# A change to a kernel

A Trainium2 kernel in raw Bass. Each change is traced through the code before it is run; then its result is given, and at the end why.

## The inputs

From the reference program:

~~~python
D_MODEL = 2048
BATCH = 1
SEQ = 512
DEPTH = 1
CHUNK = 64
Q_BLOCK = 128
ROPE_THETA = 10000.0
EPS = 1e-6
MIX_WIDTH = D_MODEL
HEAD_DIM = 128
A_WIDTH = MIX_WIDTH // 2
B_WIDTH = MIX_WIDTH - A_WIDTH
A_HEADS = A_WIDTH // HEAD_DIM
B_HEADS = B_WIDTH // HEAD_DIM
IDX_HEADS = 16
IDX_DIM = 64
TOPK_MAX = 256
SPLITS = (A_WIDTH, A_WIDTH, A_WIDTH, A_WIDTH, IDX_HEADS * IDX_DIM, IDX_DIM, IDX_HEADS,
          B_WIDTH, B_WIDTH, B_WIDTH, B_WIDTH)
N_IN = sum(SPLITS)
DEPTH_2 = 2
SB_HEADS = 8
SB_HEAD_DIM = 128
SB_WIDTH = SB_HEADS * SB_HEAD_DIM
POOL_WINDOWS = (2, 4, 8, 16)
POOL_GROUPS = len(POOL_WINDOWS)
POOL_WIDTH = D_MODEL - SB_WIDTH
POOL_GROUP_DIM = POOL_WIDTH // POOL_GROUPS
MIX_WIDTH_2 = SB_WIDTH + POOL_WIDTH
EVEN_IN = 4 * SB_WIDTH + 2 * POOL_WIDTH
BLOCK_Q = 128
RWKV_HEAD_DIM = 64
RWKV_HEADS = D_MODEL // RWKV_HEAD_DIM
DECAY_LORA = 96
ICLR_LORA = 96
GN_EPS = 64e-5
L2_EPS = 1e-12
LN_EPS = 1e-5
DEEPNORM_ALPHA = (2 * DEPTH_2) ** 0.25
def setup_inputs(seed=0):
    out = dict(first_inputs(seed))
    for name, value in second_inputs(seed + 1).items():
        if name != "x":
            out[name + "_2"] = value
    return out
def setup_inputs(seed=0):
    import zlib
    import numpy as np
    out = dict(_drawn_inputs(seed))
    spreads = {}
    factors = {'ada_b': 4.129,
     'norm_g': 8.0,
     'q_norm_g': 8.0,
     'k_norm_g': 8.0,
     'idx_k_norm_g': 8.0,
     'hgrn_lb_logits': 8.0,
     'hgrn_norm_g': 8.0,
     'ev_pool_scale_2': 4.14,
     'od_w1_2': 8.0,
     'od_w2_2': 8.0,
     'od_a0_2': 8.0,
     'od_k_k_2': 36.091,
     'od_k_a_2': 6.318,
     'od_gn_w_2': 6.85,
     'od_gn_b_2': 25.707}
    for name, (base, spread) in spreads.items():
        noise = np.random.default_rng([zlib.crc32(name.encode()), seed]).standard_normal(out[name].shape)
        drawn = base * np.exp(spread * noise) if base else spread * noise
        out[name] = jnp.asarray(drawn.astype(out[name].dtype))
    for name, factor in factors.items():
        out[name] = (out[name] * factor).astype(out[name].dtype)
    return out
~~~

## The kernel

This version passes the check below. Parts that the changes do not touch are left out, as marked.

~~~python
import math
from contextlib import ExitStack
import numpy as np
import concourse.bass as bass
from concourse import mybir
F32 = mybir.dt.float32
F32R = mybir.dt.float32r
I32 = mybir.dt.int32
ACT = mybir.ActivationFunctionType
ALU = mybir.AluOpType
AX = mybir.AxisListType
P = 128
SEQ = 512
D = 2048
KT = D // P
TB = SEQ // P
LORA = 96
KW_W = 256
SLOTS = 4
SKT = KT // SLOTS
GC = 512
HEADS = 8
HD = 128
IDX_HEADS, IDX_DIM, N_SEL = 16, 64, 128
CH = 64
NCH = SEQ // CH
PAIRS = KT
ADA_GROUPS = 3 * D // GC
RMS_EPS, LN_EPS, GN_EPS, L2_EPS = 1e-6, 1e-5, 64e-5, 1e-12
ALPHA = 4.0 ** 0.25
ATT_SCALE = HD ** -0.5
IDX_SCALE = IDX_DIM ** -0.5
WI_SCALE = IDX_HEADS ** -0.5
NEG = -1e30
INADMISSIBLE = -3.0e38
TAKEN = -3.3e38
G_KW = 0
G_QI = 1
G_ATT = G_QI + 2
G_HG = G_ATT + HEADS
G_OUT1 = G_HG + HEADS
G_EVA = G_OUT1 + 4
G_POOL = G_EVA + HEADS
G_OUT2 = G_POOL + 4
G_LORA = G_OUT2 + 4
G_RW = G_LORA + 1
G_OUT3 = G_RW + 16
GROUPS = G_OUT3 + 4
COLS = {}
_at = 0
for _name, _n in (("c", 16), ("ada_b", 48), ("norm_g", 16), ("qg", 1), ("kg", 1), ("ikg", 1), ("lb0", 8),
                  ("lb1", 8), ("hg", 1), ("pscale", 8), ("mu", 96), ("w0", 16), ("a0", 16), ("k_k", 16),
                  ("k_a", 16), ("r_k", 16), ("gn_w", 16), ("gn_b", 16), ("ln_g", 32), ("ln_b", 32), ("freq", 2)):
    COLS[_name] = _at
    _at += _n
NCOLS = _at
MATS = ("ident", "mean128", "mean64", "swap128", "swap64", "neg_suffix", "neg_ones", "later_only", "later_neg",
        "mean2048", "ones64", "strict64", "incl_each", "lev1", "lev1t", "lev2t", "lev3t", "lev4t", "lev5t", "lev6t")
NMATS = len(MATS)
PI_IN = float(np.nextafter(np.float32(math.pi), np.float32(0)))
def _two_pi_parts():
    a = math.floor(2 * math.pi * 64) / 64
    b = math.floor((2 * math.pi - a) * 2 ** 17) / 2 ** 17
    return a, b, 2 * math.pi - a - b
TWO_PI = _two_pi_parts()
BAND_W = P + 16
ROW_W = [P * (b + 1) for b in range(TB)]
ROW_O = [sum(ROW_W[:b]) for b in range(TB)]
COL_W = [SEQ - P * b for b in range(TB)]
COL_O = [sum(COL_W[:b]) for b in range(TB)]
CAUSAL = sum(ROW_W)
def wait(eng, sem, value):
    if not isinstance(value, int) or value > 0:
        eng.wait_ge(sem, value)
def tile(buf, i):
    return buf[:, bass.ds(i * SEQ, SEQ)]
def build(nc, xT, positions, cols_d, mats_d, causal_i_d, rows_d, band_d, wpool_d, lora_d, lora1_d, kw_d, ada_d, w_d, out):
    ctx = ExitStack()
    with ctx:
        def sb(name, shape, dt=F32):
            return ctx.enter_context(nc.sbuf_tensor(name, shape, dt))
        def sem(name):
            return ctx.enter_context(nc.semaphore(name))
        x1_d = nc.dram_tensor("x1_scratch", (KT, P, SEQ), F32).ap()
        rkvg_d = nc.dram_tensor("rkvg_scratch", (4, KT, P, SEQ), F32).ap()
        at = (nc.sbuf_base + 31) // 32 * 32
        WS = sb("WS", [P, (2 * KT + 4 * SKT) * SEQ])
        WS_AT = at
        def placed(name, shape, offset):
            return nc.alloc_sbuf_tensor_at(name, shape, F32R, offset=WS_AT + 4 * offset)
        XH = placed("XH", [P, KT * SEQ], 0)
        XL = placed("XL", [P, KT * SEQ], KT * SEQ)
        WH = [placed(f"WH{r}", [P, SKT, GC], (2 * KT + SKT * r) * SEQ) for r in range(2)]
        WL = [placed(f"WL{r}", [P, SKT, GC], (2 * KT + SKT * (2 + r)) * SEQ) for r in range(2)]
        X = sb("X", [P, KT * SEQ])
        RAW = [sb(f"RAW{r}", [P, SKT * GC]) for r in range(2)]
        NWK = 18
        WK = sb("WK", [P, NWK * SEQ])
        TBL = sb("TBL", [P, CAUSAL + 4 * SEQ])
        COL = sb("COL", [P, NCOLS])
        MOD = sb("MOD", [P, 48])
        LB = sb("LB", [P, 8])
        OMLB = sb("OMLB", [P, 8])
        MAT = sb("MAT", [P, NMATS * P])
        SMALL = sb("SMALL", [P, 128])
        CI = sb("CI", [P, 3 * P], I32)
        SC = sb("SC", [P, 8])
        OMU = sb("OMU", [P, 6 * KT])
        PJ = ctx.enter_context(nc.psum_tensor("PJ", [P, 4, SEQ], F32))
        AB = ctx.enter_context(nc.psum_tensor("AB", [P, 4, SEQ], F32))
        def mat(name):
            i = MATS.index(name)
            return MAT[:, i * P:(i + 1) * P]
        def col(name, i=0):
            return COL[:, bass.ds(COLS[name] + i, 1)]
        def wk(i, n=1):
            return WK[:, i * SEQ:(i + n) * SEQ]
        MASK = TBL[:, 0:CAUSAL]
        COS = TBL[:, CAUSAL:CAUSAL + SEQ]
        SIN = TBL[:, CAUSAL + SEQ:CAUSAL + 2 * SEQ]
        COSI = TBL[:, CAUSAL + 2 * SEQ:CAUSAL + 3 * SEQ]
        SINI = TBL[:, CAUSAL + 3 * SEQ:CAUSAL + 4 * SEQ]
        RESET = COSI
        BAND = TBL[:, 0:8 * BAND_W]
        WP = TBL[:, 8 * BAND_W:8 * BAND_W + SEQ]
# ... lines 126 to 129 left out
        ada_used = sem("ada_used")
        ada_added = sem("ada_added")
        ones_set = sem("ones_set")
        row_sum = sem("row_sum")
        row_out = sem("row_out")
        row_used = sem("row_used")
        silu_c = sem("silu_c")
        angles = sem("angles")
        x_sq = sem("x_sq")
        x_sq_used = sem("x_sq_used")
        x_sd = sem("x_sd")
        raw_in = [sem(f"raw_in{r}") for r in range(2)]
        wh_ready = sem("wh_ready")
        wl_ready = sem("wl_ready")
        slot_done = sem("slot_done")
        evac_a = sem("evac_a")
        evac_d = sem("evac_d")
        src_ready = sem("src_ready")
        xh_ready = sem("xh_ready")
        xl_ready = sem("xl_ready")
        table_in = sem("table_in")
        band_in = sem("band_in")
        S = {}
        def s(name):
            if name not in S:
                S[name] = sem(name)
            return S[name]
        for name in ("sq", "stat", "sd", "qn", "swapped", "roped", "scores", "masked", "expd", "probs", "pt_t",
                     "pt_a", "pt_d", "pv", "gs"):
            s("at_" + name)
        block = ctx.enter_context(nc.Block())
        ada_sum = lambda b: WS[:, b * SEQ:(b + 1) * SEQ]
        ada_row = lambda b: WS[0:1, (2 + b) * SEQ:(3 + b) * SEQ]
        SILU = SMALL[:, 32:48]
        ADA_PE = SKT - 1
        def ada_pe(pe, cg, b, squares=False):
            wait(pe, row_out, cg - 1)
            for k in range(SLOTS):
                pe.wait_ge(ada_in[k], 16 * cg + 16)
                for j in range(ADA_PE):
                    at = (k * SKT + j) * SEQ
                    m = nc.tensor.matmul(AB[0:1, 2 + b, :], SILU[:, SKT * k + j:SKT * k + j + 1], WK[:, at:at + SEQ],
                                         start=k == 0 and j == 0, stop=False)
                m.then_inc(ada_used, 1)
                if squares:
                    kt = SKT * (cg - 1) + k
                    pe.wait_ge(x_sq, kt + 1)
                    nc.tensor.matmul(AB[:, 0, :], mat("mean2048"), wk(16 + kt % 2), start=kt == 0,
                                     stop=kt == KT - 1).then_inc(x_sq_used, 1)
                if k == 0 and not (isinstance(cg, int) and cg == 0):
                    ada_columns(pe, cg - 1, 1 - b)
            pe.wait_ge(ada_added, SLOTS * cg + SLOTS)
            nc.tensor.matmul(AB[0:1, 2 + b, :], SC[:, 3:4], ada_sum(b), start=False, stop=True).then_inc(row_sum, 1)
        def ada_columns(pe, cg, b):
            pe.wait_ge(row_out, cg + 1)
            for n in range(4):
                m = nc.tensor.matmul(AB[:, 1, bass.ds(4 * cg + n, 1)], ada_row(b)[:, n * P:(n + 1) * P],
                                     mat("ident")[0:1, 0:1], start=True, stop=True)
            m.then_inc(row_used, 1)
        def ada_act(act, cg, b):
            act.wait_ge(row_sum, cg + 1)
            wait(act, row_used, cg - 1)
            nc.scalar.activation(ada_row(b), AB[0:1, 2 + b, :], ACT.Copy).then_inc(row_out, 1)
        def ada_dve(dve, cg, b):
            wait(dve, row_sum, cg - 1)
            for k in range(SLOTS):
                if k:
                    dve.drain()
                dve.wait_ge(ada_in[k], 16 * cg + 16)
                w, c = WK[:, (SKT * k + ADA_PE) * SEQ:SKT * (k + 1) * SEQ], SILU[:, SKT * k + ADA_PE:SKT * (k + 1)]
                if k == 0:
                    nc.vector.tensor_scalar(ada_sum(b), w, c, None, ALU.mult).then_inc(ada_added, 1)
                else:
                    nc.vector.scalar_tensor_tensor(ada_sum(b), w, c, ada_sum(b), ALU.mult,
                                                   ALU.add).then_inc(ada_added, 1)
        def narrow(buf, w):
            return buf[:, 0:SKT * w].rearrange("p (j n) -> p j n", j=SKT)
        def pe_slot(pe, G, k, refill=None, tiles=4, bank=None, width=P):
            bank = PJ if bank is None else bank
# ... lines 209 to 223 left out
        def pe_group(pe, G, steps=None, refill=None, tiles=4, bank=None, ago=0, width=P):
            wait(pe, evac_a, G - ago)
            wait(pe, evac_d, G - ago)
            for k in range(SLOTS):
                pe_slot(pe, G, k, refill, tiles, bank, width)
                if steps is not None:
                    steps(k)
            if steps is not None:
                steps(4)
        def act_split(act, G, k, w=GC):
            g = SLOTS * G + k
            wait(act, raw_in[k % 2], 16 * (2 * G + k // 2 + 1))
            wait(act, slot_done, g - 1)
            nc.scalar.activation(WH[k % 2][:, :, 0:w], narrow(RAW[k % 2], w), ACT.Copy).then_inc(wh_ready, 1)
        def dve_split(dve, G, k, w=GC):
            g = SLOTS * G + k
            wait(dve, wh_ready, g + 1)
            nc.vector.tensor_tensor(WL[k % 2][:, :, 0:w], narrow(RAW[k % 2], w),
                                    WH[k % 2][:, :, 0:w].bitcast(F32), ALU.subtract).then_inc(wl_ready, 1)
        s("lora_scaled")
        def dve_lora_split(dve, G, k):
            raw = narrow(RAW[k % 2], 4 * LORA)
            wait(dve, raw_in[k % 2], 16 * (2 * G + k // 2 + 1))
            for m in range(2):
                at = COLS["mu"] + KT * m + SKT * k
                nc.vector.tensor_tensor(raw[:, :, (2 + m) * LORA:(3 + m) * LORA], raw[:, :, m * LORA:(m + 1) * LORA],
                                        COL[:, at:at + SKT].unsqueeze(2).to_broadcast([P, SKT, LORA]), ALU.mult)
            dve.drain()
            nc.vector.tensor_tensor(raw[:, :, 0:2 * LORA], raw[:, :, 0:2 * LORA], raw[:, :, 2 * LORA:4 * LORA],
                                    ALU.subtract).then_inc(s("lora_scaled"), 1)
            dve_split(dve, G, k, 4 * LORA)
        def act_kw_split(act, G, k):
            act_split(act, G, k, KW_W)
        def dve_kw_split(dve, G, k):
            dve_split(dve, G, k, KW_W)
        def act_lora_split(act, G, k):
            act.wait_ge(s("lora_scaled"), k + 1)
            act_split(act, G, k, 4 * LORA)
# ... lines 262 to 295 left out
        def act_refill(act, e, src, G, tiles=range(KT)):
            for kt in tiles:
                wait(act, src_ready, KT * e + kt + 1)
                if kt % SKT == 0:
                    wait(act, slot_done, SLOTS * (G - 1) + kt // SKT + 1)
                nc.scalar.activation(tile(XH, kt), src(kt), ACT.Copy).then_inc(xh_ready, 1)
        def dve_refill(dve, e, src, tiles=range(KT)):
            for kt in tiles:
                wait(dve, xh_ready, KT * e + kt + 1)
                nc.vector.tensor_tensor(tile(XL, kt), src(kt), tile(XH, kt).bitcast(F32),
                                        ALU.subtract).then_inc(xl_ready, 1)
        def evac_act_plain(n0, n1, scale0=1.0):
            def f():
                if scale0 != 1.0:
                    nc.scalar.activation(wk(0), PJ[:, 0, :], ACT.Copy, scale=scale0)
                    nc.scalar.activation(wk(1), PJ[:, 1, :], ACT.Copy).then_inc(evac_a, 1)
                else:
                    nc.scalar.activation(WK[:, n0 * SEQ:n1 * SEQ].rearrange("p (b n) -> p b n", n=SEQ),
                                         PJ[:, n0:n1, :], ACT.Copy).then_inc(evac_a, 1)
            return f
        def evac_dve_plain(n0, n1):
            def f():
                nc.vector.tensor_copy(WK[:, n0 * SEQ:n1 * SEQ].rearrange("p (b n) -> p b n", n=SEQ),
                                      PJ[:, n0:n1, :]).then_inc(evac_d, 1)
            return f
        def transpose_blocks(dst, src):
            for t in range(TB):
                m = nc.tensor.transpose(dst[:, t * P:(t + 1) * P], src[:, t * P:(t + 1) * P], mat("ident"))
            return m
        def att_pe(pe, h, k):
            if k == 0:
                wait(pe, s("at_sq"), h + 1)
                wait(pe, s("mix_done"), h)
                for j in range(2):
                    nc.tensor.matmul(AB[:, j, :], mat("mean128"), wk(4 + j), start=True, stop=True)
                transpose_blocks(AB[:, 2, :], wk(2)).then_inc(s("at_stat"), 1)
            elif k == 1:
                wait(pe, s("at_qn"), h + 1)
                for j in range(2):
                    m = nc.tensor.matmul(AB[:, j, :], mat("swap128"), wk(j), start=True, stop=True)
                m.then_inc(s("at_swapped"), 1)
            elif k == 2:
                wait(pe, s("at_roped"), h + 1)
                for b in range(TB):
                    m = nc.tensor.matmul(AB[:, b, 0:ROW_W[b]], wk(4)[:, b * P:(b + 1) * P], wk(5)[:, 0:ROW_W[b]],
                                         start=True, stop=True)
                m.then_inc(s("at_scores"), 1)
            elif k == 3:
                wait(pe, s("at_probs"), h + 1)
                for b in range(TB):
                    for kb in range(b + 1):
                        m = nc.tensor.transpose(AB[:, kb, b * P:(b + 1) * P],
                                                WK[:, 10 * SEQ + ROW_O[b] + kb * P:10 * SEQ + ROW_O[b] + (kb + 1) * P],
                                                mat("ident"))
                m.then_inc(s("at_pt_t"), 1)
            else:
                wait(pe, s("at_pt_a"), h + 1)
                wait(pe, s("at_pt_d"), h + 1)
                for kb in range(TB):
                    m = nc.tensor.matmul(AB[:, 0, kb * P:SEQ], wk(9)[:, kb * P:(kb + 1) * P],
                                         wk(13 + kb)[:, kb * P:SEQ], start=kb == 0, stop=kb == TB - 1)
                m.then_inc(s("at_pv"), 1)
        def att_act(act, h, k):
            if k == 0:
                wait(act, s("at_stat"), h + 1)
                nc.scalar.activation(wk(6, 2).rearrange("p (b n) -> p b n", n=SEQ), AB[:, 0:2, :], ACT.Sqrt,
                                     bias=SC[:, 0:1]).then_inc(s("at_sd"), 1)
            elif k == 2:
                wait(act, s("at_masked"), h + 1)
                for b in range(TB):
                    a = WK[:, 10 * SEQ + ROW_O[b]:10 * SEQ + ROW_O[b] + ROW_W[b]]
                    m = nc.scalar.activation(a, a, ACT.Exp, bias=SMALL[:, b:b + 1], scale=ATT_SCALE,
                                             accum_out=SMALL[:, 4 + b:5 + b])
                m.then_inc(s("at_expd"), 1)
            elif k == 3:
                wait(act, s("at_pt_t"), h + 1)
                nc.scalar.activation(wk(13), AB[:, 0, :], ACT.Copy)
                nc.scalar.activation(wk(14)[:, P:SEQ], AB[:, 1, P:SEQ], ACT.Copy).then_inc(s("at_pt_a"), 1)
        def att_act_pre(act, h, G):
            nc.scalar.drain()
            nc.scalar.activation(wk(4, 2), wk(0, 2), ACT.Square).then_inc(s("at_sq"), 1)
            wait(act, evac_d, G + 1)
            wait(act, s("mix_done"), h)
            nc.scalar.activation(wk(8), wk(3), ACT.Silu).then_inc(s("at_gs"), 1)
        def att_dve(dve, h, k):
            if k == 0:
                wait(dve, s("at_stat"), h + 1)
                nc.vector.tensor_copy(wk(9), AB[:, 2, :])
                wait(dve, s("at_sd"), h + 1)
                nc.vector.reciprocal(wk(6, 2), wk(6, 2))
                dve.drain()
                nc.vector.scalar_tensor_tensor(wk(0), wk(0), col("qg"), wk(6), ALU.mult, ALU.mult)
                nc.vector.scalar_tensor_tensor(wk(1), wk(1), col("kg"), wk(7), ALU.mult,
                                               ALU.mult).then_inc(s("at_qn"), 1)
            elif k == 1:
                wait(dve, s("at_swapped"), h + 1)
                for j in range(2):
                    nc.vector.tensor_tensor(wk(6 + j), AB[:, j, :], SIN, ALU.mult)
                    nc.vector.tensor_tensor(wk(j), wk(j), COS, ALU.mult)
                dve.drain()
                nc.vector.tensor_tensor(wk(4, 2), wk(0, 2), wk(6, 2), ALU.add).then_inc(s("at_roped"), 1)
            elif k == 2:
                wait(dve, s("at_scores"), h + 1)
                for b in range(TB):
                    nc.vector.tensor_tensor(WK[:, 10 * SEQ + ROW_O[b]:10 * SEQ + ROW_O[b] + ROW_W[b]],
                                            AB[:, b, 0:ROW_W[b]], MASK[:, ROW_O[b]:ROW_O[b] + ROW_W[b]], ALU.add)
                dve.drain()
                for b in range(TB):
                    nc.vector.reduce_max(SMALL[:, 8 + b:9 + b],
                                         WK[:, 10 * SEQ + ROW_O[b]:10 * SEQ + ROW_O[b] + ROW_W[b]], AX.X)
                dve.drain()
                nc.vector.tensor_scalar(SMALL[:, 0:4], SMALL[:, 8:12], -ATT_SCALE, None,
                                        ALU.mult).then_inc(s("at_masked"), 1)
                wait(dve, s("at_expd"), h + 1)
                nc.vector.reciprocal(SMALL[:, 12:16], SMALL[:, 4:8])
                dve.drain()
                for b in range(TB):
                    a = WK[:, 10 * SEQ + ROW_O[b]:10 * SEQ + ROW_O[b] + ROW_W[b]]
                    m = nc.vector.tensor_scalar(a, a, SMALL[:, 12 + b:13 + b], None, ALU.mult)
                m.then_inc(s("at_probs"), 1)
            elif k == 3:
                wait(dve, s("at_pt_t"), h + 1)
                nc.vector.tensor_copy(wk(15)[:, 2 * P:SEQ], AB[:, 2, 2 * P:SEQ])
                nc.vector.tensor_copy(wk(16)[:, 3 * P:SEQ], AB[:, 3, 3 * P:SEQ]).then_inc(s("at_pt_d"), 1)
            else:
                wait(dve, s("at_pv"), h + 1)
                wait(dve, s("at_gs"), h + 1)
                nc.vector.tensor_tensor(tile(X, h), AB[:, 0, :], wk(8), ALU.mult).then_inc(s("mix_done"), 1)
        ix = lambda n: s("ix_" + n)
        for name in ("sq", "stat", "sd", "qn", "swapped", "roped", "key", "logits", "relu", "acc"):
            ix(name)
        def kw_pe(pe, k):
            if k == 0:
                wait(pe, ix("sq"), 1)
                nc.tensor.matmul(AB[:, 0, :], mat("mean64"), wk(4), start=True, stop=True)
                transpose_blocks(AB[:, 1, :], wk(1)).then_inc(ix("stat"), 1)
            elif k == 1:
                wait(pe, ix("qn"), 1)
                nc.tensor.matmul(AB[:, 0, :], mat("swap64"), wk(0), start=True,
                                 stop=True).then_inc(ix("swapped"), 1)
        def kw_act(act, k):
            if k == 0:
                wait(act, ix("stat"), 1)
                nc.scalar.activation(wk(6), AB[:, 0, :], ACT.Sqrt, bias=SC[:, 0:1]).then_inc(ix("sd"), 1)
        def kw_act_pre(act):
            nc.scalar.drain()
            nc.scalar.activation(wk(4), wk(0), ACT.Square).then_inc(ix("sq"), 1)
        def kw_dve(dve, k):
            if k == 0:
                wait(dve, ix("stat"), 1)
                nc.vector.tensor_scalar(wk(17), AB[:, 1, :], WI_SCALE, None, ALU.mult)
                wait(dve, ix("sd"), 1)
                nc.vector.reciprocal(wk(6), wk(6))
                dve.drain()
                nc.vector.scalar_tensor_tensor(wk(0), wk(0), col("ikg"), wk(6), ALU.mult,
                                               ALU.mult).then_inc(ix("qn"), 1)
            elif k == 1:
                wait(dve, ix("swapped"), 1)
                nc.vector.tensor_tensor(wk(6), AB[:, 0, :], SINI, ALU.mult)
                nc.vector.tensor_tensor(wk(8), wk(0), COSI, ALU.mult)
                dve.drain()
                nc.vector.tensor_tensor(wk(9), wk(8), wk(6), ALU.add).then_inc(ix("key"), 1)
        def qi_pe(pe, u, k):
            if k == 0:
# ... lines 460 to 463 left out
                for j in range(4):
                    m = nc.tensor.matmul(AB[:, j, :], mat("swap64"), wk(j), start=True, stop=True)
                m.then_inc(ix("swapped"), 1)
            elif k == 1:
                wait(pe, ix("roped"), u + 1)
                n = 0
                for hh in range(8):
# ... lines 471 to 479 left out
        def qi_act(act, u, k):
            if k == 1:
                for n in range(32):
                    b = n % 4
                    wait(act, ix("logits"), 32 * u + n + 1)
                    wait(act, ix("acc"), 32 * u + n - 1)
                    nc.scalar.activation(wk(13 + n % 2)[:, 0:ROW_W[b]], AB[:, n % 4, 0:ROW_W[b]], ACT.Relu,
                                         scale=IDX_SCALE).then_inc(ix("relu"), 1)
        def qi_dve(dve, u, k):
            if k == 0:
                wait(dve, ix("swapped"), u + 2)
                for j in range(4):
                    nc.vector.tensor_tensor(wk(4 + (j % 4)), AB[:, j, :], SINI, ALU.mult)
                    nc.vector.tensor_tensor(wk(j), wk(j), COSI, ALU.mult)
                dve.drain()
                nc.vector.tensor_tensor(wk(0, 4), wk(0, 4), wk(4, 4), ALU.add).then_inc(ix("roped"), 1)
            elif k == 1:
                for n in range(32):
# ... lines 498 to 515 left out
        def select_rounds(dve, n):
            for r in range(n):
                for b in range(1, TB):
                    a = WK[:, 10 * SEQ + ROW_O[b]:10 * SEQ + ROW_O[b] + ROW_W[b]]
                    nc.vector.max(SMALL[:, 16 + 8 * b:24 + 8 * b], a)
                dve.drain()
                for b in range(1, TB):
                    a = WK[:, 10 * SEQ + ROW_O[b]:10 * SEQ + ROW_O[b] + ROW_W[b]]
                    nc.vector.match_replace(a, SMALL[:, 16 + 8 * b:24 + 8 * b], a, TAKEN)
                dve.drain()
# ... lines 526 to 541 left out
        for name in ("sig", "forget", "logf", "sums", "exps", "scaled", "tok", "v", "kl", "prod", "state", "o",
                     "sq", "ms", "sd"):
            hg(name)
        chunked = lambda a: a.rearrange("p (c n) -> p c n", n=CH)
        halves = lambda a, w: a.rearrange("p (c n) -> p c n", n=w)
        def hg_act_pre(act, h, G):
            nc.scalar.drain()
            wait(act, evac_d, G + 1)
            wait(act, s("mix_done"), HEADS + h)
            nc.scalar.activation(wk(4), wk(0), ACT.Silu)
            nc.scalar.activation(wk(5), wk(3), ACT.Silu)
            nc.scalar.activation(wk(6), wk(1), ACT.Sigmoid).then_inc(hg("sig"), 1)
            wait(act, hg("forget"), h + 1)
            nc.scalar.activation(wk(7), wk(6), ACT.Ln).then_inc(hg("logf"), 1)
        def hg_act_decays(act, h):
            wait(act, hg("sums"), h + 1)
            nc.scalar.activation(wk(12), wk(11), ACT.Exp, scale=-1.0)
            nc.scalar.activation(wk(11), wk(11), ACT.Exp)
            nc.scalar.activation(wk(9), wk(9), ACT.Exp)
            nc.scalar.activation(wk(14), wk(14), ACT.Exp)
            nc.scalar.activation(wk(10), wk(10), ACT.Exp)
            nc.scalar.activation(wk(13), wk(8), ACT.Exp)
            nc.scalar.activation(SMALL[:, 16:24], wk(8)[:, CH - 1:SEQ:CH], ACT.Exp).then_inc(hg("exps"), 1)
        def hg_dve_pre(dve, h):
            wait(dve, hg("sig"), h + 1)
            nc.vector.tensor_scalar(wk(6), wk(6), OMLB[:, bass.ds(h, 1)], LB[:, bass.ds(h, 1)], ALU.mult,
                                    ALU.add).then_inc(hg("forget"), 1)
            dve.drain()
            nc.vector.tensor_scalar(wk(1), wk(6), -1.0, 1.0, ALU.mult, ALU.add)
        def hg_dve_decays(dve, h):
# ... lines 572 to 576 left out
            for w, t in ((CH, 9), (CH // 2, 14)):
                b4, t4 = halves(wk(8), w), halves(wk(t), w)
                mid = b4[:, :, w // 2 - 1:w // 2].to_broadcast([P, SEQ // w, w // 2])
                nc.vector.tensor_tensor(t4[:, :, 0:w // 2], mid, b4[:, :, 0:w // 2], ALU.subtract)
                nc.vector.tensor_tensor(t4[:, :, w // 2:w], b4[:, :, w // 2:w], mid, ALU.subtract)
            b4 = halves(wk(8), CH // 4)
            nc.vector.tensor_tensor(halves(wk(11), CH // 4), b4,
                                    b4[:, :, CH // 8 - 1:CH // 8].to_broadcast([P, 4 * NCH, CH // 4]), ALU.subtract)
            nc.vector.tensor_tensor(chunked(wk(10)), b3[:, :, CH - 1:CH].to_broadcast([P, NCH, CH]), b3,
                                    ALU.subtract).then_inc(hg("sums"), 1)
            wait(dve, hg("exps"), h + 1)
# ... lines 588 to 595 left out
        blocks = lambda a: a.rearrange("p (t n) -> p t n", n=P)
        level_mask = lambda l: CI[:, l * P:(l + 1) * P].unsqueeze(1).to_broadcast([P, TB, P])
        VP = lambda t: WK[:, 15 * SEQ + 2 * P * t:15 * SEQ + 2 * P * (t + 1)]
        ST = lambda c: WK[:, 6 * SEQ + c * P:6 * SEQ + (c + 1) * P]
        def hg_pe(pe, h, k):
            if k == 1:
# ... lines 602 to 605 left out
                for bank, z in ((2, 9), (3, 14)):
                    for t in range(TB):
                        ts = slice(t * P, (t + 1) * P)
                        m = nc.tensor.matmul(AB[:, bank, ts], wk(z)[:, ts], wk(z)[:, ts], start=True, stop=True)
                m.then_inc(hg("tok"), 1)
            elif k == 2:
                wait(pe, hg("v"), h + 1)
                wait(pe, hg("kl"), h + 1)
                for t in range(TB):
                    ts = slice(t * P, (t + 1) * P)
                    nc.tensor.matmul(AB[:, 2, ts], wk(12)[:, ts], wk(11)[:, ts], start=True, stop=True)
                for t in range(TB):
# ... lines 618 to 620 left out
            elif k == 3:
                wait(pe, hg("state"), h + 1)
                for t in range(TB):
                    ts = slice(t * P, (t + 1) * P)
                    nc.tensor.matmul(AB[:, 3, ts], wk(17)[:, ts], wk(9)[:, ts], start=True, stop=True)
                    for c in (2 * t, 2 * t + 1):
                        if c:
                            cs = slice(c * CH, (c + 1) * CH)
                            m = nc.tensor.matmul(AB[:, 3, cs], ST(c), wk(13)[:, cs], start=False,
                                                 stop=True, skip_group_check=True)
                m.then_inc(hg("o"), 1)
            elif k == 4:
                wait(pe, hg("sq"), h + 1)
                nc.tensor.matmul(AB[:, 0, :], mat("mean128"), wk(11), start=True, stop=True).then_inc(hg("ms"), 1)
        def hg_act(act, h, k):
            if k == 0:
# ... lines 637 to 640 left out
            elif k == 3:
                wait(act, hg("o"), h + 1)
                nc.scalar.activation(wk(10), AB[:, 3, :], ACT.Copy)
                nc.scalar.activation(wk(11), AB[:, 3, :], ACT.Square).then_inc(hg("sq"), 1)
            elif k == 4:
                wait(act, hg("ms"), h + 1)
                nc.scalar.activation(wk(12), AB[:, 0, :], ACT.Sqrt, bias=SC[:, 0:1]).then_inc(hg("sd"), 1)
        def hg_dve(dve, h, k):
            if k == 0:
                hg_dve_decays(dve, h)
            elif k == 1:
# ... lines 652 to 660 left out
                for half in range(2):
                    rows = slice(half * CH, (half + 1) * CH)
                    m = nc.vector.tensor_copy(
                        WK[rows, 15 * SEQ:17 * SEQ].rearrange("p (t c n) -> p t c n", c=2, n=P)[:, :, half, :],
# ... lines 665 to 677 left out
            elif k == 4:
                wait(dve, hg("sd"), h + 1)
                nc.vector.reciprocal(wk(12), wk(12))
                dve.drain()
                nc.vector.scalar_tensor_tensor(wk(10), wk(10), col("hg"), wk(12), ALU.mult, ALU.mult)
                dve.drain()
                nc.vector.tensor_tensor(tile(X, HEADS + h), wk(10), wk(5), ALU.mult).then_inc(s("mix_done"), 1)
        SUM, RSTD = TBL[:, 0:SEQ], TBL[:, SEQ:2 * SEQ]
        SQR = [TBL[:, (2 + i) * SEQ:(3 + i) * SEQ] for i in range(2)]
        for name in ("in", "added", "stored"):
            s("res_" + name)
        def out_act(act, g, n, gate, bank):
            def f():
                wait(act, s("res_added"), g)
                for j in (2, 3):
                    scale = MOD[:, bass.ds(32 + n + j, 1)] if gate else 1.0
                    m = nc.scalar.activation(wk(14 + j), bank[:, j, :], ACT.Copy, scale=scale)
                m.then_inc(evac_a, 1)
            return f
        def out_dve(dve, g, n, kind, bank, G):
            def f():
# ... lines 699 to 717 left out
                else:
                    dve.drain().then_inc(s("res_added"), 1)
                    for j in range(4):
                        nc.vector.tensor_tensor(SUM, SUM, tile(X, n + j), ALU.add)
                        dve.drain()
            return f
        for name in ("sum", "mean", "xc", "sq", "used", "sd", "scaled", "out"):
            s("ln_" + name)
        def ln_pe(pe, l):
            wait(pe, s("ln_sum"), l + 1)
            nc.tensor.matmul(AB[:, 0, :], mat("mean2048"), SUM, start=True, stop=True).then_inc(s("ln_mean"), 1)
            for kt in range(KT):
                wait(pe, s("ln_sq"), KT * l + kt + 1)
                nc.tensor.matmul(AB[:, 1, :], mat("mean2048"), SQR[kt % 2], start=kt == 0,
                                 stop=kt == KT - 1).then_inc(s("ln_used"), 1)
        def ln_act(act, l):
            for kt in range(KT):
                wait(act, s("ln_xc"), KT * l + kt + 1)
                wait(act, s("ln_used"), KT * l + kt - 1)
                nc.scalar.activation(SQR[kt % 2], tile(X, kt), ACT.Square).then_inc(s("ln_sq"), 1)
            wait(act, s("ln_used"), KT * (l + 1))
            nc.scalar.activation(RSTD, AB[:, 1, :], ACT.Sqrt, bias=SC[:, 1:2]).then_inc(s("ln_sd"), 1)
            for kt in range(KT):
                wait(act, s("ln_scaled"), KT * l + kt + 1)
                nc.scalar.activation(tile(X, kt), tile(X, kt), ACT.Identity, scale=col("ln_g", KT * l + kt),
                                     bias=col("ln_b", KT * l + kt)).then_inc(s("ln_out"), 1)
        def ln_dve(dve, l):
            dve.drain().then_inc(s("ln_sum"), 1)
            wait(dve, s("ln_mean"), l + 1)
            for kt in range(KT):
                nc.vector.tensor_tensor(tile(X, kt), tile(X, kt), AB[:, 0, :],
                                        ALU.subtract).then_inc(s("ln_xc"), 1)
            wait(dve, s("ln_sd"), l + 1)
            nc.vector.reciprocal(RSTD, RSTD)
            dve.drain()
            for kt in range(KT):
                nc.vector.tensor_tensor(tile(X, kt), tile(X, kt), RSTD, ALU.mult).then_inc(s("ln_scaled"), 1)
# ... lines 755 to 757 left out
        PK = lambda i, kb: WK[:, i * SEQ + COL_O[kb]:i * SEQ + COL_O[kb] + COL_W[kb]]
        BASE = 2 * HEADS
        def sb_act_pre(act, h, G):
            wait(act, evac_d, G + 1)
            wait(act, s("mix_done"), BASE + h)
            nc.scalar.activation(wk(16), wk(3), ACT.Silu).then_inc(sk("gs"), 1)
        def sb_pe(pe, h, k):
# ... lines 765 to 773 left out
            elif k == 2:
                wait(pe, sk("sp"), h + 1)
                for kb in range(TB):
                    more = kb < TB - 1
                    m = nc.tensor.matmul(AB[:, kb, kb * P:SEQ], mat("neg_suffix"), PK(10, kb), start=True,
                                         stop=not more)
                    if more:
# ... lines 781 to 789 left out
        def later_sum(kb):
            if kb == 2:
                return PK(10, 3)
            o = 13 * SEQ + (0 if kb == 0 else COL_W[1])
            return WK[:, o:o + COL_W[kb + 1]]
# ... lines 795 to 847 left out
        PBASE = BASE + HEADS
        def pool_act_pre(act, g, G):
            wait(act, evac_d, G + 1)
            wait(act, s("mix_done"), PBASE + g)
            nc.scalar.activation(wk(14, 2), wk(2, 2), ACT.Silu).then_inc(pk("gs"), 1)
# ... lines 853 to 878 left out
        def pool_act(act, g, k):
            if k == 0:
                wait(act, pk("u_t"), g + 1)
                nc.scalar.activation(wk(4), AB[:, 0, :], ACT.Copy).then_inc(pk("u_a"), 1)
            elif k == 1:
                wait(act, pk("pooled"), g + 1)
                nc.scalar.activation(blocks4(wk(6, 2)), AB[:, 2:4, :], ACT.Copy).then_inc(pk("copied"), 1)
        blocks4 = lambda a: a.rearrange("p (b n) -> p b n", n=SEQ)
        def pool_dve(dve, g, k):
            if k == 0:
                wait(dve, pk("u_t"), g + 1)
                nc.vector.tensor_copy(wk(5), AB[:, 1, :]).then_inc(pk("u_d"), 1)
            elif k == 2:
                wait(dve, pk("mixed"), g + 1)
                wait(dve, pk("gs"), g + 1)
                for d in range(2):
                    nc.vector.scalar_tensor_tensor(tile(X, HEADS + 2 * g + d), AB[:, d, :], col("pscale", 2 * g + d),
                                                   wk(14 + d), ALU.mult, ALU.mult)
                dve.drain().then_inc(s("mix_done"), 1)
        s("mix_scaled")
        ZERO = SC[:, 5:6]
        def mix_act(act, e, k, G):
            for kt in range(SKT * k, SKT * (k + 1)):
                wait(act, xl_ready, KT * e + kt - 7)
                nc.scalar.activation(wk(4 + kt % 8), tile(X, kt), ACT.Identity, bias=ZERO,
                                     scale=OMU[:, bass.ds(KT * (e - 3) + kt, 1)]).then_inc(s("mix_scaled"), 1)
            act_refill(act, e, lambda kt: wk(4 + kt % 8), G, range(SKT * k, SKT * (k + 1)))
        def mix_dve(dve, e, k):
            for kt in range(SKT * k, SKT * (k + 1)):
                mixed = wk(4 + kt % 8)[:, 1:SEQ]
                wait(dve, s("mix_scaled"), KT * (e - 5) + kt + 1)
                nc.vector.scalar_tensor_tensor(mixed, tile(X, kt)[:, 0:SEQ - 1], col("mu", KT * (e - 3) + kt),
                                               mixed, ALU.mult, ALU.add).then_inc(src_ready, 1)
            dve_refill(dve, e, lambda kt: wk(4 + kt % 8), range(SKT * k, SKT * (k + 1)))
        TW, TA = TBL[:, 4 * SEQ:5 * SEQ], TBL[:, 5 * SEQ:6 * SEQ]
        s("rk_stored")
        def lora_act(act):
            nc.scalar.activation(blocks4(wk(12, 2))[0:LORA], AB[0:LORA, 2:4, :], ACT.Copy).then_inc(evac_a, 1)
        def lora_dve(dve):
            dve.wait_ge(evac_a, G_LORA + 1)
            for m, t in enumerate((TW, TA)):
                nc.vector.tensor_copy(t[0:LORA, 0:1], AB[0:LORA, m, 0:1])
                nc.vector.tensor_tensor(t[0:LORA, 1:SEQ], AB[0:LORA, m, 1:SEQ], wk(12 + m)[0:LORA, 0:SEQ - 1], ALU.add)
            dve.drain().then_inc(evac_d, 1)
        def rw_act(act, n, bank):
            def f():
                wait(act, s("rk_stored"), 16 * n)
                nc.scalar.activation(blocks4(wk(0, 2)), bank[:, 0:2, :], ACT.Copy).then_inc(evac_a, 1)
            return f
        def rw_dve(dve, n, bank):
            def f():
                wait(dve, s("rk_stored"), 16 * n)
                nc.vector.tensor_copy(blocks4(wk(2, 2)), bank[:, 2:4, :]).then_inc(evac_d, 1)
            return f
        def ws(i, n=1):
            buf, first = ((WS, 0) if i < 48 else (RAW[0], 48) if i < 52 else (RAW[1], 52) if i < 56 else
                          (TBL, 54) if i < 58 else (WK, 42))
            return buf[:, (i - first) * SEQ:(i - first + n) * SEQ]
# ... lines 937 to 952 left out
        T_K, T_D, T_E, T_VT = 20, 22, 24, 26
        T_KT, T_DT, T_ET, T_VV = 28, 30, 32, 34
        T_N, T_L, T_X, T_Y, T_W = 36, (38, 40), 42, 44, 46
        T_P, T_Q, T_F = 40, 42, 46
        T_KE, T_R1, T_GG, T_S, T_RE, T_REFF, T_BV, T_RD = 48, 50, 52, 54, 56, 57, 58, 59
        T_O, T_O2 = T_EBP, T_EN
        DEC, DECN = SMALL[:, 80:88], SMALL[:, 88:96]
        LW2 = TBL[0:LORA, SEQ:SEQ + 2 * P]
        LEVELS = 5
# ... lines 962 to 969 left out
        def wv_pool(pool, p):
            pool.wait_ge(wv("nt_sb"), p + 1)
            for i in range(LEVELS):
                if i == 1:
                    pool.wait_ge(wv("xy"), 11 * p + 2)
                if i >= 2:
                    pool.wait_ge(wv("wm"), 10 * p + 2 * i - 2)
                nc.gpsimd.tensor_tensor(by_mat(ws(T_L[i % 2], 2)), by_mat(ws(T_N, 2)), mats8(f"lev{i + 2}t"),
                                        ALU.mult).then_inc(wv("lmask"), 1)
        def wv_load(sp, p):
            for m in range(4):
                sp.dma_start(ws(m), rkvg_d[m, bass.ds(p, 1), :, :].rearrange("a p n -> (a p) n")
                             ).then_inc(wv("in"), 16)
        def wv_load_lora(sp, p):
            sp.dma_start(LW2.rearrange("p (j n) -> p j n", j=2),
                         lora_d.rearrange("p (j n) -> p j n", j=2)[:, :, bass.ds(p * P, P)]
                         ).then_inc(wv("lw_in"), 16)
        def pe_inputs(pe, q, part):
            if part == 1:
                pe.wait_ge(wv("lw_in"), 16 * q + 16)
                nc.tensor.matmul(bank(6), LW2[:, 0:P], TW[0:LORA, :], start=True, stop=True)
                nc.tensor.matmul(bank(7), LW2[:, P:2 * P], TA[0:LORA, :], start=True,
                                 stop=True).then_inc(wv("lora"), 1)
            elif part == 2:
                pe.wait_ge(wv("kksq"), q + 1)
                pe.wait_ge(wv("sig"), q + 1)
                nc.tensor.matmul(bank(6), mat("ones64"), ws(T_NORM), start=True, stop=True).then_inc(wv("ss"), 1)
        def act_inputs(act, q, part):
            if part == 1:
                act.wait_ge(wv("kk"), q + 1)
# ... lines 1000 to 1016 left out
        def dve_inputs(dve, q, part):
            V, STT, TS = nc.vector.tensor_tensor, nc.vector.scalar_tensor_tensor, nc.vector.tensor_scalar
            if part == 0:
                dve.wait_ge(wv("in"), 64 * q + 64)
                TS(ws(T_KK), ws(T_KEY), col("k_k", q), None, ALU.mult).then_inc(wv("kk"), 1)
            elif part == 2:
                dve.wait_ge(wv("sig"), q + 1)
# ... lines 1024 to 1049 left out
        def products(b, lhs, rhs, done, width=P):
            for c in range(NCH):
                o = bc(b, c) if width == P else bank(b)[:, c * width:(c + 1) * width]
                m = nc.tensor.matmul(o, lhs(c), rhs(c), start=True, stop=True)
            m.then_inc(done, 1)
        def pe_matrices(pe, q, piece):
# ... lines 1056 to 1078 left out
            elif piece == 8:
                nc.tensor.matmul(bank(3), mat("ones64"), ws(T_BONUS), start=True, stop=True).then_inc(wv("bonus"), 1)
        def act_matrices(act, q):
            for i, (dst, b) in enumerate(((T_KT, 4), (T_DT, 6), (T_VV, 4), (T_ET, 6))):
                act.wait_ge(wv("tok"), 4 * q + i + 1)
                nc.scalar.activation(two(ws(dst, 2)), banks(b), ACT.Copy).then_inc(wv("tok_sb"), 1)
            act.wait_ge(wv("nt"), q + 1)
            nc.scalar.activation(two(ws(T_N, 2)), banks(4), ACT.Copy).then_inc(wv("nt_sb"), 1)
        def dve_rr(dve, q):
            nc.vector.tensor_tensor(ws(T_RR), ws(T_R), ws(T_EB), ALU.mult).then_inc(wv("rr"), 1)
        def dve_first_blocks(dve, q):
            V = nc.vector.tensor_tensor
# ... lines 1091 to 1101 left out
        def dve_masks(dve, q):
            V = nc.vector.tensor_tensor
            dve.wait_ge(wv("bt"), q + 1)
            V(by_mat(ws(T_KE, 2)), bm(4), mats8("strict64"), ALU.mult)
            dve.wait_ge(wv("gh"), 2 * q + 2)
            incl = mat("incl_each")[:, 0:CH].unsqueeze(1).to_broadcast([P, NCH, CH])
            V(chunked(ws(T_RD)), chunked(bank(6)), incl, ALU.mult)
            V(chunked(ws(T_RE)), chunked(bank(7)), incl, ALU.mult)
            dve.drain().then_inc(wv("bt_sb"), 1)
        def dve_last_inputs(dve, q):
            V = nc.vector.tensor_tensor
            dve.wait_ge(wv("bonus"), q + 1)
            V(ws(T_BV), bank(3), ws(T_V), ALU.mult).then_inc(wv("bv"), 1)
            nc.vector.tensor_copy(DEC, DECN)
            V(ws(T_GS), ws(T_G), ws(T_SG), ALU.mult)
            dve.drain().then_inc(wv("free"), 1)
        def wv_pe(pe, p, more):
# ... lines 1119 to 1157 left out
            O = lambda c: bank(3)[:, c * CH:(c + 1) * CH]
# ... lines 1159 to 1175 left out
            pe.wait_ge(wv("o"), p + 1)
            nc.tensor.matmul(bank(2), mat("mean64"), ws(T_O), start=True, stop=True).then_inc(wv("omean"), 1)
            if more:
                pe_matrices(pe, p + 1, 7)
            pe.wait_ge(wv("osq"), p + 1)
            nc.tensor.matmul(bank(2), mat("mean64"), ws(T_O2), start=True, stop=True).then_inc(wv("ovar"), 1)
            if more:
                pe_matrices(pe, p + 1, 8)
        def state(c):
            return wc(T_GG, 0) if c == 1 else wc(T_S, c)
# ... lines 1186 to 1212 left out
        def wv_dve(dve, p, more):
            V, STT = nc.vector.tensor_tensor, nc.vector.scalar_tensor_tensor
# ... lines 1215 to 1258 left out
        RSET = TBL[:, 0:SEQ]
# ... lines 1260 to 1279 left out
            def w_load_narrow(G, weights, w):
                for k in range(SLOTS):
                    wait(sp, wl_ready, SLOTS * G + (k - 1))
                    sp.dma_start(RAW[k % 2][:, 0:SKT * w], weights[k]).then_inc(raw_in[k % 2], 16)
            def w_load_lora(G):
                for k in range(SLOTS):
                    sp.wait_ge(wl_ready, SLOTS * G + (k - 1))
                    sp.dma_start(narrow(RAW[k % 2], 4 * LORA)[:, :, 0:2 * LORA],
                                 lora1_d[k].rearrange("p (j n) -> p j n", j=SKT)).then_inc(raw_in[k % 2], 16)
            def w_load(G, first=G_QI):
                for k in range(SLOTS):
                    sp.wait_ge(wl_ready, SLOTS * G + (k - 1))
                    sp.dma_start(RAW[k % 2][:, :], w_d[bass.ds(G - first, 1), k, :, :].rearrange("a p n -> (a p) n")
                                 ).then_inc(raw_in[k % 2], 16)
# ... lines 1294 to 1317 left out
        def _(pool):
            pool.wait_ge(ix("roped"), 2)
            pool.dma_start(RESET, rows_d[:, 0:SEQ]).then_inc(table_in, 16)
            pool.wait_ge(s("mix_done"), HEADS)
# ... lines 1322 to 1374 left out
            def pe_out(G0, refill, steps=None):
                pe_group(pe, G0, refill=refill, bank=PJ, ago=1, steps=steps)
                pe_group(pe, G0 + 1, bank=AB, ago=1)
                with pe.Fori(1, 2) as i:
                    pe_group(pe, G0 + 2 * i, bank=PJ, ago=1)
                    pe_group(pe, G0 + 2 * i + 1, bank=AB, ago=1)
            def last_hg_pe(k):
                for j in ((0, 1), (2, 3, 4), (), (), ())[k]:
                    hg_pe(pe, HEADS - 1, j)
# ... lines 1384 to 1456 left out
            def act_out(G0, done, gate, next_split=act_split):
                with act.Fori(0, 1) as i:
                    for j, bank in enumerate((PJ, AB)):
                        act_group(act, G0 + 2 * i + j, out_act(act, done + 2 * i + j, 8 * i + 4 * j, gate, bank))
                for j, bank in enumerate((PJ, AB)):
                    act_group(act, G0 + 2 + j, out_act(act, done + 2 + j, 8 + 4 * j, gate, bank),
                              next_split=next_split if j else act_split)
# ... lines 1464 to 1511 left out
        def _(dve):
# ... lines 1513 to 1604 left out
            def dve_out(G0, done, kind, next_split=dve_split):
                with dve.Fori(0, 1) as i:
                    for j, bank in enumerate((PJ, AB)):
                        G = G0 + 2 * i + j
                        dve_group(dve, G, out_dve(dve, done + 2 * i + j, 8 * i + 4 * j, kind, bank, G))
                for j, bank in enumerate((PJ, AB)):
                    G = G0 + 2 + j
                    dve_group(dve, G, out_dve(dve, done + 2 + j, 8 + 4 * j, kind, bank, G),
                              next_split=next_split if j else dve_split)
# ... lines 1614 to 1660 left out
            with dve.Fori(0, 1) as i:
                for j, b in enumerate((PJ, AB)):
                    G = G_OUT3 + 2 * i + j
                    dve_group(dve, G, out_dve(dve, 8 + 2 * i + j, 8 * i + 4 * j, 3, b, G))
            for j, b in enumerate((PJ, AB)):
                G = G_OUT3 + 2 + j
# ... lines 1667 to 1682 left out
        low = (k >> l == m >> l) & ((k >> (l - 1)) % 2 == 1) & ((m >> (l - 1)) % 2 == 0)
# ... lines 1684 to 1702 left out
def by_channel(v):
    return np.ascontiguousarray(np.asarray(v).reshape(-1, P).T)
def pack_group(w):
    n = w.shape[1]
    return np.ascontiguousarray(w.reshape(SLOTS, SKT, P, n).transpose(0, 2, 1, 3).reshape(SLOTS, P, SKT * n))
def pack(x, c, positions, ada_w, ada_b, norm_g, w_in, q_norm_g, k_norm_g, idx_k_norm_g, hgrn_lb_logits,
# ... lines 1709 to 1712 left out
    cols = np.concatenate(
        [by_channel(c), by_channel(ada_b), by_channel(norm_g), by_channel(q_norm_g), by_channel(k_norm_g),
         by_channel(np.tile(np.asarray(idx_k_norm_g).reshape(-1), 2)), by_channel(hgrn_lb_logits),
# ... lines 1716 to 1721 left out
    def put(columns):
        nonlocal at
        w[at] = pack_group(columns)
        at += 1
    def padded(width, *parts):
        z = np.zeros((D, width), np.float32)
        for first, a in parts:
            z[:, first:first + a.shape[1]] = a
        return z
# ... lines 1731 to 1761 left out
def kernel(**inputs):
    import concourse.bacc as _bacc
    from concourse.bass_utils import run_bass_kernel_spmd as _run
    nc = _bacc.Bacc("TRN2", target_bir_lowering=False, num_devices=1)
    arrays = pack(**{k: np.asarray(v) for k, v in inputs.items()})
    args = [nc.dram_tensor(n, a.shape, mybir.dt.from_np(a.dtype), kind="ExternalInput").ap()
            for n, a in arrays.items()]
    out = nc.dram_tensor("out", (KT, P, SEQ), F32, kind="ExternalOutput").ap()
    build(nc, *args, out)
    r = _run(nc, [arrays], core_ids=[0])
    return np.ascontiguousarray(r.results[0]["out"].reshape(D, SEQ).T)[None]
~~~

## The check

Each version is built for the chip and then run in the instruction-level simulator with its race detector on. The run must end, and the outputs must be finite and agree with the reference within bounds. A version can fail by a data race, a semaphore race, a deadlock, NaN or inf, wrong values, a read of memory that it has not written, or a refusal by the build. The simulator fills memory that was never written with NaN and refuses most reads of bytes that still belong to an earlier tile. The race detector takes semaphore waits and drains, with what follows from them, as order. Queue order serves between TensorE's matmuls and transposes, except in the row-tile case below; on another engine it does not order a compute instruction's write after an earlier compute instruction's read, whatever the distance. It also counts as data races, when nothing orders them, two engines on one PSUM bank and 32-partition quadrant, reads included; two matmuls from different row tiles of one tiling mode into one bank and quadrant; and two Pool instructions in which different Q7 cores both read or both write the same 16 partitions, the cores being counted from each operand's start partition. A wait on an engine's compute instruction covers its earlier compute instructions. Most reads of SBUF or PSUM bytes last written under another tensor's name are refused, padding included.

## Change 1, to the kernel above

~~~diff
--- before.py
+++ after.py
@@ -154,7 +154,7 @@
             if name not in S:
                 S[name] = sem(name)
             return S[name]
-        for name in ("sq", "stat", "sd", "qn", "swapped", "roped", "scores", "masked", "expd", "probs", "pt_t",
+        for name in ("sq", "stat", "sd", "roped", "scores", "masked", "expd", "probs", "pt_t",
                      "pt_a", "pt_d", "pv", "gs"):
             s("at_" + name)
         block = ctx.enter_context(nc.Block())
@@ -330,10 +330,7 @@
                     nc.tensor.matmul(AB[:, j, :], mat("mean128"), wk(4 + j), start=True, stop=True)
                 transpose_blocks(AB[:, 2, :], wk(2)).then_inc(s("at_stat"), 1)
             elif k == 1:
-                wait(pe, s("at_qn"), h + 1)
-                for j in range(2):
-                    m = nc.tensor.matmul(AB[:, j, :], mat("swap128"), wk(j), start=True, stop=True)
-                m.then_inc(s("at_swapped"), 1)
+                return
             elif k == 2:
                 wait(pe, s("at_roped"), h + 1)
                 for b in range(TB):
@@ -385,13 +382,16 @@
                 nc.vector.reciprocal(wk(6, 2), wk(6, 2))
                 dve.drain()
                 nc.vector.scalar_tensor_tensor(wk(0), wk(0), col("qg"), wk(6), ALU.mult, ALU.mult)
-                nc.vector.scalar_tensor_tensor(wk(1), wk(1), col("kg"), wk(7), ALU.mult,
-                                               ALU.mult).then_inc(s("at_qn"), 1)
+                nc.vector.scalar_tensor_tensor(wk(1), wk(1), col("kg"), wk(7), ALU.mult, ALU.mult)
+                dve.drain()
             elif k == 1:
-                wait(dve, s("at_swapped"), h + 1)
-                for j in range(2):
-                    nc.vector.tensor_tensor(wk(6 + j), AB[:, j, :], SIN, ALU.mult)
-                    nc.vector.tensor_tensor(wk(j), wk(j), COS, ALU.mult)
+                low, high = slice(0, P // 2), slice(P // 2, P)
+                qk = lambda i, part: wk(i, 2)[part].rearrange("p (j n) -> p j n", j=2)
+                pair = lambda t, part: t[part].unsqueeze(1).to_broadcast([part.stop - part.start, 2, SEQ])
+                nc.vector.scalar_tensor_tensor(qk(6, low), qk(0, high), -1.0, pair(SIN, high), ALU.mult, ALU.mult)
+                nc.vector.tensor_tensor(qk(6, high), qk(0, low), pair(SIN, low), ALU.mult)
+                dve.drain()
+                nc.vector.tensor_tensor(qk(0, slice(0, P)), qk(0, slice(0, P)), pair(COS, slice(0, P)), ALU.mult)
                 dve.drain()
                 nc.vector.tensor_tensor(wk(4, 2), wk(0, 2), wk(6, 2), ALU.add).then_inc(s("at_roped"), 1)
             elif k == 2:
~~~

### Trace

1. Hunks, in order.
 - Hunk 1 drops "qn" and "swapped" from the list that creates the `at_` semaphores.
 - Hunk 2: `att_pe` at k == 1 becomes `return`. Two swap128 matmuls into AB banks 0 and 1, the wait on `at_qn` and the increment of `at_swapped` go.
 - Hunk 3a: in `att_dve` k == 0 the wk(1) scaling loses its increment of `at_qn`, and a `dve.drain()` follows.
 - Hunk 3b: k == 1 loses the wait on `at_swapped` and the reads of AB. Two half-partition products write wk(6,2) from wk(0,2) and SIN. A drain, an in-place multiply of wk(0,2) by COS, another drain and the old add into wk(4,2) follow.

2. Semaphores. Does anything still wait on a removed name? The printed waits on `s("at_qn")` and `s("at_swapped")` were the PE's one and the DVE's one, and both are removed with their increments. The index branch uses `ix("qn")` and `ix("swapped")`, which are "ix_" names and untouched. `steps(1)` ignores the return value, so `return` is harmless. Head h now runs at_sq, at_stat, at_sd, at_roped, at_scores: PE k == 0 waits for `at_sq` >= h+1 from ACT, DVE waits for `at_stat` and `at_sd` >= h+1, and PE k == 2 waits for `at_roped` >= h+1. For h = 0 each count is 1, for h = 3 it is 4, for h = 7 it is 8. Each still has one increment per head and no cycle appears.

3. PSUM banks. At k == 2 the PE writes AB[:, b, 0:ROW_W[b]] for b = 0..3. Who read those banks last?
 - ACT reads AB[:, 0:2] in the Sqrt, which carries `at_sd`. DVE waits on `at_sd` before the reciprocal, and the add that carries `at_roped` comes later, so PE is ordered after ACT.
 - DVE reads AB[:, 2] into wk(9). That is an earlier DVE instruction covered by `at_roped`.
 - For h >= 1, bank 3 was last read in the previous head, in the copy carrying `at_pt_d`, which PE waited for at k == 4.
 The removed matmuls were the only writers of banks 0 and 1 in between, so the order over every bank holds through `at_roped`.

4. DVE hazards, since the DRAIN between ops is not a read-after-write fence on the same engine (the Trainium skill, "VectorE: DVE Perf Modes").
 - wk(0) and wk(1) are written by the two scalings, then read by the half products. The added `dve.drain()` at the end of k == 0 lies between.
 - wk(6) and wk(7) are read by the scalings, then overwritten by the half products. The same drain orders this write after read.
 - The two half products write rows 0–63 and 64–127 of wk(6,2), disjoint, and read rows 64–127 and 0–63 of wk(0,2). No overlap between them.
 - The COS multiply overwrites wk(0,2), which both half products read. The drain after them closes it.
 - The add reads wk(0,2) and wk(6,2), and the last drain follows the multiply. Closed.

5. Other engines on these bytes.
 - wk(0,2): ACT reads it in the Square, whose `at_sq` leads through PE to `at_stat`, which DVE waits on before anything. The PE read by swap128 is gone.
 - wk(4,2): written by ACT's Square, read by PE's mean128 matmuls. The transposes that carry `at_stat` are later TensorE instructions, so the DVE add is ordered after the matmul reads.
 - wk(6,2): ACT wrote it with `at_sd`, waited on.
 - ACT's next evacuation into wk(0), wk(1) follows its own k == 2 wait on `at_masked`, which DVE increments after the add. The exact place in `act_group` is left out, but this dependency is not one that the removed PE step supplied to ACT.
 - SIN and COS: written during setup, by lines left out. ACT's and PE's increments for each head are still waited on at k == 0 by DVE, so the loss of `at_swapped` removes no order on tables that precede the heads.

6. Shapes. `wk(0, 2)` is [128, 1024]; `[part]` with slice(64, 128) gives [64, 1024], rearranged to [64, 2, 512]. `pair(SIN, high)` is [64, 512] to [64, 1, 512] to [64, 2, 512] by a zero step; sizes 64, 2, 512 agree with in0 and out. The same `unsqueeze(1).to_broadcast` idiom stands in `level_mask`. For the full slice the shape is [128, 2, 512] on all three. Dim 0 alone carries the partitions, as SBUF operands require.

7. Partition starts. Can two SBUF inputs start in different quadrants, which the Trainium skill, "VectorE: DVE Perf Modes", gives as a build refusal or hang? Product one: wk(0) at 64 and SIN[high] at 64, same quadrant; output at 0. Product two: wk(0) at 0 and SIN[low] at 0; output at 64. COS multiply and add: all at 0. That explains the choice of SIN[high] for the low result. In that model an output's quadrant matters only for whether an instruction is held, and it is compared with the last output's quadrant, not with the inputs'. -1.0 is an immediate, so it adds no pointer scalar. All operands are fp32 in SBUF, and the access of 64 partitions from 0 or 64 stays inside the 128.

8. Values. The old product at row p was (swap128 transposed times q)[p] times SIN[p]. The new one gives row p < 64: −q[p+64]·SIN[p+64], and row p+64: q[p]·SIN[p]. This is equal when swap128 carries −1 for the low rows, exchanges halves, and SIN has equal values at p and p+64. The standard half rotation with the frequencies repeated has exactly that form. Where is the sign kept? If it were in SIN through a negative frequency, the low rows would come out right and the high rows negated. The contents of `mats` and `freq` are in left-out lines, so this cannot be confirmed on the page. The printed lines give no sign contradiction: SIN is used as one table for both q and k after a swap matrix, and nothing printed negates it.

9. In-place reuse: `qk(0, ...)` as both in0 and out has the identical pattern, and `tensor_tensor` has no 2-port mode, so elements are written where they were read. Key and query each get their own j, with the same SIN and COS, as in the old loop over j.

10. Weighing. No race, deadlock, shape fault or illegal operand was found. The one residue is the sign and duplication of SIN in unseen constants, which would show as wrong values. The riskiest new access is the half product that writes wk(6,2) across partitions, and it is closed by the added `dve.drain()` at the end of k == 0 and the one before the COS multiply. The forecast is that the version will pass.

Verdict before the run: it passes the check (chance of passing: 85 in 100).

### Result

The version passed the check. It also gave the right result on a Trainium2 chip.

## Why change 1 passed

A near version deadlocked:

~~~text
DeadlockException: Deadlock detected!
simulate(): machine quiescent with 17 timeline(s) still parked — deadlock:
  Core 0: DVE waits for PE, PE waits for ACT, ACT waits for DVE.
  The program has branches, so an instruction said to be still to come may never run.
  Core 0: DVE is stuck at I-10370 (TensorTensor, kernel.py:398): at_scores (Sem134) is 0 and must be >= 1. PE I-1790 (Matmult, kernel.py:335) would add 1, but comes 57 instructions after I-1730
~~~

From that version to this one:

~~~diff
--- before.py
+++ after.py
@@ -330,4 +330,6 @@
                     nc.tensor.matmul(AB[:, j, :], mat("mean128"), wk(4 + j), start=True, stop=True)
                 transpose_blocks(AB[:, 2, :], wk(2)).then_inc(s("at_stat"), 1)
+            elif k == 1:
+                return
             elif k == 2:
                 wait(pe, s("at_roped"), h + 1)
~~~

`att_pe` is an `if`/`elif` chain whose last branch is a bare `else` meant for k == 4. With the swap128 matmuls gone, k == 1 has no PE work, yet `pe_group` still calls `steps(k)` with k = 1. The lines `elif k == 1:` and `return` keep that call out of the `else`.

The near version differs only by lacking those two lines. There k == 1 runs the `else`, whose first line is `wait(pe, s("at_pt_a"), h + 1)`. ACT increments `at_pt_a` at its k == 3, after its k == 2 wait on `at_masked`; DVE increments `at_masked` only after `wait(dve, s("at_scores"), h + 1)`; PE increments `at_scores` only at k == 2, behind the stuck call. That is the printed cycle: DVE on PE, PE on ACT, ACT on DVE. `at_scores` is 0 and the Matmult I-1790 comes 57 instructions after I-1730, likely the parked PE wait; the message does not name its semaphore.

The deciding rule, Python's branch selection plus the semaphore cycle, comes from the code and the message. In the kernel before the change, the k == 1 branch held the matmuls and so also kept k == 1 out of the `else`.

The new data path holds through the three drains, equal start quadrants for each instruction's SBUF inputs, and `at_roped`.

The trace in hindsight. The forecast was right. Steps 3, 4 and 7 carry the pass: bank order through `at_roped`, the drains, and input start quadrants. Step 2 found no cycle, but its remark that "`return` is harmless" misses that the line is necessary: without it k == 1 enters the `else` and the near version deadlocks. Step 10 accordingly did not name that line as a risk. Step 5 leaned on the left-out `act_group`, and step 8 on the left-out `mats` and `freq`. The agreeing outputs settle step 8's doubt: the sign and the repetition of SIN suit the new products within the check's bounds.

To carry over. When one step of an `if`/`elif` chain ending in a bare `else` loses its work while its caller still passes that index, check which branch the index now reaches and which semaphores that branch waits on.
